# A change to a kernel

A Trainium2 kernel in raw Bass. Each change is traced through the code before it is run; then its result is given, and at the end why.

## The inputs

From the reference program:

~~~python
D_MODEL = 1024
BATCH = 1
SEQ = 256
DEPTH = 2
GRID_W = 64
CTX_LEN = 256
EPS = 1e-6
F32 = jnp.float32
MLA_HEADS = 4
MLA_Q_RANK = 256
MLA_KV_RANK = 128
MLA_NOPE = 64
MLA_ROPE = 32
MLA_V = 64
MLA_QK = MLA_NOPE + MLA_ROPE
Q_BLOCK = 128
ROPE_BASE = 10000.0
HG_HEADS = 4
HG_DK = 64
HG_DV = 64
ML_HEADS = 4
ML_DK = 64
ML_DV = 64
RT_HEADS = 4
RT_DK = 64
RT_DV = 64
CHUNK = 64
N_BRANCH = 4
BRANCH_W = 256
D_FF = 4 * D_MODEL
IN_SIZES = (
    MLA_Q_RANK, MLA_KV_RANK, MLA_ROPE,
    HG_HEADS * HG_DK, HG_HEADS * HG_DV, HG_HEADS * HG_DK, HG_HEADS * HG_DK, HG_HEADS * HG_DV,
    ML_HEADS * ML_DK, ML_HEADS * ML_DK, ML_HEADS * ML_DV, ML_HEADS * ML_DV, 4 * ML_HEADS,
    RT_HEADS * RT_DK, RT_HEADS * RT_DK, RT_HEADS * RT_DV, RT_HEADS * RT_DV,
    N_BRANCH * D_MODEL,
)
IN_WIDTH = sum(IN_SIZES)
kernel_name = 'hybrid_mla_hgrn2_mlstm_retention_dit'
~~~

The reference program's inputs, by name, type and shape:

~~~text
x: float32 [1, 256, 1024]
c: float32 [1, 1024]
ctx: float32 [1, 256, 1024]
c_ctx: float32 [1024]
w_mod: float32 [2, 1024, 6144]
b_mod: float32 [2, 6144]
norm1_g: float32 [2, 1024]
norm2_g: float32 [2, 1024]
w_in: float32 [2, 1024, 7856]
mla_qa_g: float32 [2, 256]
mla_kva_g: float32 [2, 128]
w_uq: float32 [2, 256, 384]
w_ukv: float32 [2, 128, 512]
mla_qn_g: float32 [2, 96]
mla_kn_g: float32 [2, 96]
hg_lb_raw: float32 [2, 256]
hg_norm_g: float32 [2, 64]
ml_gate_b: float32 [2, 16]
ml_norm_g: float32 [2, 64]
rt_decay_logit: float32 [2, 2, 4]
rt_norm_g: float32 [2, 64]
w_branch: float32 [2, 4, 256, 1024]
w_out: float32 [2, 1024, 1024]
w_ff1: float32 [2, 1024, 4096]
w_ff2: float32 [2, 4096, 1024]
~~~

## The kernel

This version passes the check below. Parts that the changes do not touch are left out, as marked.

~~~python
from contextlib import ExitStack
import concourse.bass as bass
from concourse import mybir
ALU = mybir.AluOpType
ACT = mybir.ActivationFunctionType
F32 = mybir.dt.float32
F32R = mybir.dt.float32r
BF16 = mybir.dt.bfloat16
U16 = mybir.dt.uint16
AX_X = mybir.AxisListType.X
P = 128
D = 1024
KD = D // P
LAT = 256
T = 512
DEPTH = 2
HEADS = 4
HD = 64
# ... lines 19 to 23 left out
MERGES = [(l, n, m) for l in range(DEPTH) for n in (2 - 1, 2, 3, 0) for m in range(KD)]
SLOTS = 3
SLOT = KD * 256 + 2 * 256
# ... lines 27 to 40 left out
class Signal:
    def __init__(self, sem, reached):
        self.sem, self.reached, self.count, self.events = sem, reached, 0, {}
    def up(self, event):
        self.count += 1
        self.events[event] = self.count
        return self.sem, 1
    def at(self, event):
        return self.sem, self.reached.get(event, 1)
def extra(l, stage, i):
# ... lines 51 to 71 stand in the diff
ML_FILL = (5, 6, 7)
def rt_fill(l, n):
    return (n,) if l == 0 else (2 * n, 2 * n + 1)
PARTED = [("in", n) for n in ("hff", "hfb", "hv", "hg", "mq", "mk", "mv", "mo", "rq", "rk", "rv", "rg")]
PARTED += [("gate", HG, j) for j in range(4)] + [("in", "kv"), ("in", "ql")]
PARTED += [("gate", n, j) for n in (ML, RT, MLA) for j in range(4)] + [("out", b) for b in range(4)]
VALUES = ("hv", "mv", "rv")
FF_STEPS = 4 * KD
def part_key(l, part):
    return (part[0], l) + part[1:]
def part_product(l, part):
    kind, j = part[0], part[-1]
    if kind == "in":
        return j, l, 3 if j in VALUES else 1
    return ("wo", l, 2 * j + 1) if kind == "out" else ("gt", l, part[1], 2 * j + 1)
# ... lines 87 to 93 left out
def ff_block(l, f):
    half, i = divmod(f, 2 * KD)
    return ("ff1", l, KD * half + i) if i < KD else ("ff2", l, i - KD, half)
# ... lines 97 to 101 left out
def weight_plan():
    plan = []
# ... lines 104 to 133 left out
def build(nc, io, reached):
    with ExitStack() as ctx:
        def sb(name, cols, dt=F32):
            return ctx.enter_context(nc.sbuf_tensor(name, [P, cols], dt))
        signals = {}
# ... lines 139 to 145 stand in the diff
        par = sb("par", 2 * NPAR)
        SQ = sb("SQ", 2 * T)[:, :].rearrange("p (a t) -> p a t", a=2)
        RS = sb("RS", 2 * T)[:, :].rearrange("p (a t) -> p a t", a=2)
        SG = sb("SG", 3 * T)[:, :].rearrange("p (a t) -> p a t", a=3)
        zero4 = sb("zero4", 4)[:, :]
        aroot = sb("aroot", 8 + 32)
        bsum = sb("bsum", 16)[:, :].rearrange("p (g x) -> p g x", g=2)
        broot = sb("broot", 16)[:, :].rearrange("p (g x) -> p g x", g=2)
        asum = sb("asum", 16)[:, :].rearrange("p (g x) -> p g x", g=2)
        lden = sb("lden", 16)
        cs = sb("cs", KD * 2)
        wide = sb("wide", KD * 46)[:, :].rearrange("p (k c) -> p k c", k=KD)
        mrow = sb("mrow", 256)[:, :]
        modt = sb("modt", 2 * 96)
        coef = sb("coef", 2 * 32)
# ... lines 161 to 171 stand in the diff
        OUT = OUT[:, :].rearrange("p (n j t) -> p n j t", n=2, j=2)
        PS = [ctx.enter_context(nc.psum_tensor(f"ps{b}", [P, T], F32)) for b in range(ROTATING + 2)]
        def unit(i, n=1):
            return arena[:, i * T:(i + n) * T]
        def tab(name, rows=P):
            a, b = TF[name]
            return tf[0:rows, a:b]
# ... lines 179 to 181 left out
        def prm(l, name, rows=P):
            a, b = PAR[name]
            return par[0:rows, l * NPAR + a:l * NPAR + b]
        csv = cs[:, :].rearrange("p (k s) -> p k s", k=KD)
        modv = modt[:, :].rearrange("p (l m s) -> p l m s", l=2, m=48)
        coefv = coef[:, :].rearrange("p (l w k s) -> p l w k s", l=2, w=2, k=KD)
# ... lines 188 to 191 left out
        def part(i, n):
# ... lines 193 to 214 left out
        LATE = unit(0, 4).rearrange("p (h t) -> p h t", h=HEADS)
# ... lines 216 to 219 left out
        PT = [unit(20, n).rearrange("p (h c t) -> p h c t", h=HEADS, c=n) for n in (4, 2)]
# ... lines 221 to 255 left out
        ACOS, ASIN = unit(27)[0:QK, 0:LAT], unit(27)[0:QK, LAT:T]
        AQL = unit(22, 2).rearrange("p (j t) -> p j t", j=2)
        AKV = unit(24)
        AV = unit(25, 2).rearrange("p (s f) -> p s f", s=4)
        AQ = unit(28, 4).rearrange("p (h t) -> p h t", h=HEADS)
        AK = unit(32, 4).rearrange("p (h t) -> p h t", h=HEADS)
        AP_ = [unit(36 + i) for i in range(4)]
        APT = [unit(i, 2).rearrange("p (s t) -> p s t", s=4) for i in (40, 42, 13, 15)]
        product = signal("product")
        loaded = [signal(f"loaded{i}") for i in range(SLOTS)]
        s_const = signal("constants_loaded")
        s_input = [signal(f"input_loaded{i}") for i in range(2)]
        s_masks = signal("masks_loaded")
        s_first = [signal(f"first_modulation_loaded{i}") for i in range(2 * FIRST)]
        s_rtab = signal("retention_tables_loaded")
# ... lines 271 to 276 stand in the diff
        s_nrm = signal("normed")
        s_h = signal("mixer_input")
        s_pa = signal("projected_scalar")
        s_pv = signal("projected_vector")
        s_hd = signal("hgrn_decayed")
# ... lines 282 to 310 left out
        plan = weight_plan()
        place = {key: n for n, key in enumerate(plan)}
        blocks_last = reached.get("block_last", {})
        new_last = {}
        frees = reached.get("frees", {})
        new_frees = {}
        banks = reached.get("banks", {})
# ... lines 318 to 325 stand in the diff
                return [(0, KD * (b - a), io["w_in"][l, :, KD * a:KD * b])] + last
            if kind == "gate":
                n, j = key[2], key[3]
                a = KD * (GATES0 + n * D + j * 256)
                return [(0, 2048, io["w_in"][l, :, a:a + 2048]),
                        (2048, 2560, io["w_branch"][l, :, (4 * n + j) * 512:(4 * n + j + 1) * 512])]
            if kind == "up":
                return [(0, 768, io["w_uq"][l]), (768, 1280, io["w_ukv"][l])]
            if kind == "out":
                return [(0, 2048, io["w_out"][l, :, key[2] * 2048:(key[2] + 1) * 2048])]
            if kind == "ff1":
                return [(0, 2048, io["w_ff1"][l, :, key[2] * 2048:(key[2] + 1) * 2048])]
            n = 2 * key[2] + key[3]
            return [(0, 2048, io["w_ff2"][l, :, n * 2048:(n + 1) * 2048])]
        slot_count = [0] * SLOTS
        ready = []
        for n, key in enumerate(plan):
            slot_count[n % SLOTS] += 16 * len(sources(key))
            ready.append(slot_count[n % SLOTS])
        def weights(pe, key, cols=None):
            n = place[key]
            pe.wait_ge(loaded[n % SLOTS].sem, ready[n])
            return ring[:, (n % SLOTS) * SLOT:(n % SLOTS + 1) * SLOT]
        FW, BW = slice(0, 64), slice(64, P)
# ... lines 350 to 362 left out
        def _(pe):
            turn = [0]
            holder = {}
            def bank(name, fixed=None):
                b = ROTATING + fixed if fixed is not None else turn[0] % ROTATING
                turn[0] += fixed is None
                before = holder.get(b)
# ... lines 370 to 381 left out
            def split(l, part):
                kind, c = part[0], 256
# ... lines 384 to 387 left out
            def parted(key, l, part, j, x_hi, x_lo, n, first=None, m=P):
# ... lines 389 to 391 left out
                for k in range(KD):
                    if j == 0 and k % 4 == 0:
                        pe.wait_ge(*s_ml.at(("w", l, part, k // 4)))
# ... lines 395 to 444 left out
            def modulation(key):
                pack = pack_of(key)
                i = key[2] - pack[1]
                w = weights(pe, key)[:, 0:2048].rearrange("p (k c) -> p k c", k=KD)
                ps = bank(("mrow", pack), fixed=1) if i == 0 else PS[ROTATING + 1]
                modulate_rows(ps, w, i, i == 0, key == pack_end(pack)).then_inc(*product.up(key))
                new_last[key] = key
            def modulation_columns(pack):
                n = pack[2]
                pe.wait_ge(*s_row.at(("row", pack)))
                ps = bank(("mcol", pack))
                for j in range(2):
                    last = pe.matmul(ps[:, j * 2 * n:(j + 1) * 2 * n], mrow[:, j * P:(j + 1) * P], tab("sel")[:, 0:2 * n],
                                     start=True, stop=True)
                last.then_inc(*product.up(("mcol", pack)))
            def first_rows(i):
                if i == 0:
                    pe.wait_ge(*s_sil.at("wide"))
                ps = bank(("mrow", i), fixed=-2 + i % 2)
                for x in range(2):
                    pe.wait_ge(s_first[2 * i + x].sem, 16)
# ... lines 466 to 498 left out
            def norm_sum(l, w):
                n = T if (w == 0 or l == 0) else LAT
                if l == 0 and w == 0:
                    ps = bank(("ss", l, w, 0), fixed=0)
                    pe.wait_ge(*s_sum.at(("sum", l, w, KD - 1)))
# ... lines 504 to 508 left out
                pe.wait_ge(*s_sum.at(("sum", l, w, KD - 2)))
# ... lines 510 to 616 left out
            def hgrn_values(l):
# ... lines 618 to 621 left out
                for j in range(2):
                    ps = bank(("o", HG, l, j), fixed=j)
                    for i in range(2 * rounds):
# ... lines 625 to 634 left out
                        blocks = [(PT[l][:, :, i, :], i), (XP1[:, :, other * P:(other + 1) * P], other)]
# ... lines 636 to 654 left out
            def mlstm_rows(l):
                pe.wait_ge(*s_lv.at(("before", l, 1, 3)))
# ... lines 657 to 688 left out
            def mlstm(l):
                nt = T if l == 0 else LAT
                pe.wait_ge(*s_lv.at(("rows", l)))
# ... lines 692 to 707 left out
            def mlstm_values(l, h):
                for d in range(2):
                    ps = bank(("lo", l, h, d))
                    pe.wait_ge(*s_lv.at(("prob", l, h, d)))
                    for g in range(2 if l == 0 else 1):
                        for i in range(2):
                            own = [s for s in range(2) if (s <= i if d == 0 else s >= i)]
                            blocks = [(4 + s if g else s, 2 * g + s) for s in own]
# ... lines 716 to 892 left out
            pe.wait_ge(s_const.sem, 16 * CONSTS)
            for l in range(DEPTH):
# ... lines 895 to 899 left out
                first_products(l)
                def fill(tiles):
                    for name, j in tiles:
                        proj(l, name, j)
                        if j == (1 if name in VALUES else 0):
# ... lines 905 to 912 stand in the diff
                for L in LEVELS:
                    hgrn_level(l, L)
                    fill(FILL[L])
                hgrn_cross(l)
                fill(FILL[128])
# ... lines 918 to 923 left out
                if l == 0:
                    modulation_columns(PACKS[0])
# ... lines 926 to 959 left out
                for b in range(4):
                    for j in range(2):
                        parted(("wo", l, 2 * b + j), l, ("out", b), j, A_HI, A_LO, nt,
                               "a" if b + j == 0 else None)
                        if l == 0 and b + j == 0:
                            modulation_columns(PACKS[2])
                    new_last[("out", l, b)] = ("wo", l, 2 * b + 1)
                norm_sum(l, 1)
                ff_first(l)
# ... lines 969 to 978 stand in the diff
                key = plan[n]
                if n >= SLOTS and blocks_last:
# ... lines 981 to 986 stand in the diff
                    sp.dma_start(ring[:, base + a:base + b], src).then_inc(loaded[n % SLOTS].sem, 16)
            sp.dma_start(csv, io["c"]).then_inc(s_const.sem, 16)
            sp.dma_start(par[:, :], io["params"]).then_inc(s_const.sem, 16)
            sp.dma_start(tf[:, :], io["tables"]).then_inc(s_const.sem, 16)
            for i in range(2):
                sp.dma_start(X[:, 4 * i:4 * i + 4], io["x"][:, 4 * i:4 * i + 4]).then_inc(s_input[i].sem, 16)
# ... lines 993 to 999 stand in the diff
            load_first(1)
            load_first(2)
            load_first(3)
            load(2)
            sp.dma_start(tb[:, :], io["tables16"]).then_inc(s_masks.sem, 16)
            for n in range(3, len(plan)):
                load(n)
                if plan[n][0] == "gate" and plan[n][2:] == (HG, 1):
                    l = plan[n][1]
# ... lines 1009 to 1014 stand in the diff
                        sp.dma_start(io["spill"][:, ks], X[:, ks, 0:LAT]).then_inc(s_spill[i].sem, 16)
                if plan[n][0] == "gate" and plan[n][2:] == (RT, 2):
                    l = plan[n][1]
                    sp.wait_ge(*s_og.at(("og", RT, l, 1)))
                    if l:
                        for i in range(2):
                            sp.wait_ge(s_spill[i].sem, 16)
                    sp.dma_start(XR[:, :, 0:LAT] if l else XR, io["spill"] if l else io["x"]).then_inc(s_xr.sem, 16)
                if plan[n][0] == "up":
                    sp.wait_ge(*s_og.at(("og", HG, plan[n][1], 1)))
                    sp.dma_start(unit(27)[0:QK], io["tables_mla"]).then_inc(s_atab.sem, 16)
            sp.wait_ge(*s_x.at(("x", DEPTH - 1, 1, KD - 1)))
            sp.dma_start(io["out"], X[:, :, 0:LAT]).then_inc(s_out.sem, 16)
            sp.wait_ge(s_out.sem, 16)
        @block.scalar
        def _(act):
            def square(l, w, k):
                n = T if (w == 0 or l == 0) else LAT
                if l == 0 and w == 0 and k % 4 == 0:
                    act.wait_ge(s_input[k // 4].sem, 16)
# ... lines 1035 to 1046 left out
            def norm(l, w):
# ... lines 1048 to 1063 left out
                for s in range(1 if l == 0 and w == 0 else n // LAT):
# ... lines 1065 to 1070 left out
                    act.activation(r, r, ACT.Exp, scale=-0.5).then_inc(*s_sq.up(("rt", l, w, s)))
# ... lines 1072 to 1076 left out
                for k in range(KD):
                    for s in range(n // LAT):
# ... lines 1079 to 1082 left out
                        a = slice(s * LAT, (s + 1) * LAT)
# ... lines 1084 to 1087 left out
                    if l == 0 and w == 0 and k % 2 == 0 and k // 2 + 1 < FIRST:
                        first_rows(k // 2 + 1)
            def first_rows(i):
                ps = read(act, ("mrow", i))
                freed(("mrow", i), "modulation_rows", ("row", i))
                if i >= 2:
# ... lines 1094 to 1099 stand in the diff
                    act.wait_ge(*product.at(("mcol", PACKS[PACKS.index(pack) - 1])))
                freed(("mrow", pack), "modulation_rows", ("row", pack))
                act.activation(mrow, PS[ROTATING + 1][:, 0:256], ACT.Copy).then_inc(*s_row.up(("row", pack)))
            def part_high(l, part):
# ... lines 1104 to 1109 stand in the diff
                h = KD * (b - a) // 2
                for x in range(2):
                    act.activation(hi[:, h * x:h * (x + 1)], raw[:, h * x:h * (x + 1)], ACT.Copy)\
                        .then_inc(*s_mh.up(("w", l, part, x)))
            def hgrn_halves(l):
                act.wait_ge(*s_hp.at(("pt", l, 32, 1, 1 - l)))
                for j in range(2 if l == 0 else 1):
                    for d, (rows, t) in enumerate(((FW, BW), (BW, FW))):
                        ps = read(act, ("hl", l, 64, d, j))
                        freed(("hl", l, 64, d, j), "hgrn_cross", ("x64", l, d, j))
                        o = PT[l][rows].rearrange("p h c t -> p (h c) t")[:, 8 * j:8 * j + 8, t]
                        act.activation(o, ps[rows, :].rearrange("p (x t) -> p x t", x=8), ACT.Copy)\
                            .then_inc(*s_hx.up(("x64", l, d, j)))
            def gate_high(l):
                raw = weights(act, ("in", l, "mo"))[:, 2048:2048 + KD * 16].rearrange("p (k c) -> p k c", k=KD)
# ... lines 1125 to 1129 left out
            def merged_high(l, ks):
                nt = T if l == 0 else LAT
                for k in ks:
                    act.wait_ge(*s_ma.at(("acc", l, MLA, k)))
                    act.activation(A_HI[:, k, 0:nt], ACC[:, k, 0:nt], ACT.Copy, scale=0.5).then_inc(*s_mh.up(("a", l, k)))
            def split_high(l, f):
                if f == 2:
                    act.wait_ge(*product.at(("wo", l, 5)))
# ... lines 1138 to 1203 left out
            def branch_features(n, l):
# ... lines 1205 to 1216 left out
                for j in range(2):
                    act.wait_ge(*s_oa.at(("oln", n, l, j)))
                    act.activation(RS[:, j, 0:nt], RS[:, j, 0:nt], ACT.Exp, scale=-0.5).then_inc(*s_oa.up(("ort", n, l, j)))
            def branch_tokens(l):
                rounds = range(2 if l == 0 else 1)
                act.wait_ge(*s_lp.at(("add", l, HEADS - 1)))
                for g in rounds:
                    src = LOT[:, 2 * g:2 * g + 2, :, :].rearrange("p s h f -> p (s h f)")
                    act.activation(SQ[:, g, :], src, ACT.Square).then_inc(*s_oa.up(("osq", ML, l, g)))
# ... lines 1226 to 1228 left out
                for g in rounds:
                    act.wait_ge(*s_ov.at(("sum", ML, l, g)))
                    act.activation(broot[:, g, :], bsum[:, g, :], ACT.Sqrt, bias=tab("eps"), scale=1.0 / HD)\
                        .then_inc(*s_oa.up(("ort", ML, l, g)))
            def merge(l, n, ms=range(KD)):
                nt = T if l == 0 else LAT
                for m in ms:
# ... lines 1236 to 1240 left out
                    if i >= 3:
                        before = MERGES[i - 3]
                        act.wait_ge(*(s_mv.at(("mp", *before)) if before[1] == HG else s_ma.at(("acc", *before))))
                    act.activation(SG[:, i % 3, 0:nt], ps[:, 0:nt], ACT.Tanh, scale=0.5).then_inc(*s_sg.up(("sg", l, n, m)))
                    if n == MLA and m >= 2:
                        merged_high(l, [m - 2])
            def log_sigmoid_parts(a, b, src):
                act.activation(a, src, ACT.Abs).then_inc(*s_la.up(("ls", "abs", act_step[0])))
                act.wait_ge(*s_la.at(("ls", "abs", act_step[0])))
                act.activation(a, a, ACT.Exp, scale=-1.0).then_inc(*s_la.up(("ls", "exp", act_step[0])))
# ... lines 1251 to 1267 left out
            def mlstm(l):
# ... lines 1269 to 1272 left out
                act.activation(EMT[:, 0:nt // P, :], ps[:, 0:nt // 2].rearrange("p (s g) -> p s g", g=64), ACT.Exp,
                               scale=-1.0).then_inc(*s_la.up(("em", l)))
# ... lines 1275 to 1285 left out
            def retention_decay(l, h):
                if h == 0:
                    act.wait_ge(s_rtab.sem, 16 * (l + 1))
                    act.wait_ge(*s_rv.at(("lgam", l)))
                for d, (far, e) in enumerate(((RADF, RD[h]), (RADB, RDB))):
                    if h and d:
                        act.wait_ge(*s_rp.at(("d", l, h - 1)))
                    act.activation(e, far, ACT.Exp, scale=lgam(l, d, h)).then_inc(*s_ra.up(("e", l, h, d)))
            def mla_keys(l):
# ... lines 1295 to 1298 left out
                act.activation(SQ[:, 0, :], ps[:, :], ACT.Square).then_inc(*s_aa.up(("kvsq", l)))
# ... lines 1300 to 1325 left out
            def mla_head_norms(l):
# ... lines 1327 to 1341 left out
                for x in range(2):
# ... lines 1343 to 1352 left out
                    for h in range(HEADS):
                        r = AP_[h][0:QK, 0:n]
                        act.wait_ge(*s_aa.at(("hln", l, x, h)))
                        act.activation(r, r, ACT.Exp, scale=-0.5).then_inc(*s_aa.up(("hrt", l, x, h)))
                merge(l, ML, [4])
            def mla_exp(l, h, g, n):
                w = T if g == 0 else LAT
                for i in range(2):
# ... lines 1361 to 1366 left out
                    act.activation(AP_[c][:, 0:w], ps[:, 0:w], ACT.Exp, bias=sm[:, 52 + c:53 + c], scale=QK ** -0.5,
                                   accum_out=asum[:, g, 4 * i + h:4 * i + h + 1]).then_inc(*s_aa.up(("exp", l, h, g, i)))
# ... lines 1369 to 1379 left out
            act.wait_ge(s_const.sem, 16 * CONSTS)
            act.wait_ge(*s_mod.at("zero"))
            act.activation(wide[:, :, 14:16], csv, ACT.Silu).then_inc(*s_sil.up("wide"))
            act.wait_ge(*s_mod.at("lbdiff"))
            act.activation(lbt[:, 4:8], lbt[:, 0:4], ACT.Sigmoid).then_inc(*s_sil.up("lb"))
            retention_decays()
            for l in range(DEPTH):
                nt = T if l == 0 else LAT
                norm(l, 0)
                part_high(l, ("in", "hq"))
                for name in ("hff", "hfb", "hq"):
                    for j in range(2):
                        evac(l, name, j)
                    if name == "hfb":
# ... lines 1394 to 1401 stand in the diff
                    evac(l, "hg", j)
                part_high(l, ("in", "mk"))
                for j in range(2):
                    evac(l, "mq", j)
                part_high(l, ("in", "mv"))
# ... lines 1407 to 1450 left out
                if l == 0:
                    modulation_rows(PACKS[2])
# ... lines 1453 to 1455 left out
                for f in range(FF_STEPS):
                    first = ff_block(l, f)[0] == "ff1"
                    if first:
                        hidden(l, 2 * ff_block(l, f)[2])
                    m = f - 3 * KD
                    if m > 0 and l + 1 < DEPTH:
                        square(l + 1, 0, m - 1)
                    if 0 < f and f + 2 < FF_STEPS:
# ... lines 1464 to 1471 stand in the diff
                n = T if (w == 0 or l == 0) else LAT
                if l == 0 and w == 0:
                    for k in range(1, KD):
                        sum_square(l, w, k)
                    for i in range(2):
                        dve.wait_ge(s_input[i].sem, 16)
# ... lines 1478 to 1480 left out
                raw = NR if w else ACC
# ... lines 1482 to 1499 left out
            def input_low(l, w, k):
# ... lines 1501 to 1503 left out
                if l and not w:
                    dve.wait_ge(s_spill[k // 6].sem, 16)
# ... lines 1506 to 1511 left out
            def sum_square(l, w, k):
                n = T if (w == 0 or l == 0) else LAT
                dve.wait_ge(*s_sq.at(("sq", l, w, k)))
                if k > 1:
                    dve.wait_ge(*s_sum.at(("sum", l, w, k - 1)))
                dve.tensor_tensor(ACC[:, 0, 0:n], ACC[:, 0, 0:n], ACC[:, k, 0:n], ALU.add)\
                    .then_inc(*s_sum.up(("sum", l, w, k)))
            def part_low(l, part):
# ... lines 1520 to 1524 left out
                for x in range(2):
                    c = slice(h * x, h * (x + 1))
                    dve.wait_ge(*s_mh.at(("w", l, part, x)))
                    dve.tensor_tensor(lo[:, c], raw[:, c], hi[:, c], ALU.subtract).then_inc(*s_ml.up(("w", l, part, x)))
# ... lines 1529 to 1555 left out
            def first_modulation(i):
                ps = read(dve, ("mcol", i))
                freed(("mcol", i), "modulation", ("first", i))
                m = modv[:, 0, 0:16, :].rearrange("p (x q j) s -> p q j x s", x=2, q=FIRST)[:, i]
                b = prm(0, "bmod")[:, 0:16].rearrange("p (x q j) -> p q j x", x=2, q=FIRST)[:, i]
                dve.tensor_tensor(m, ps[:, 0:8].rearrange("p (j x s) -> p j x s", j=2, x=2),
                                  b.unsqueeze(3).broadcast_to([P, 2, 2, 2]), ALU.add).then_inc(*s_mod.up(("first", i)))
                dve.wait_ge(*s_mod.at(("first", i)))
                k = slice(2 * i, 2 * i + 2)
                dve.scalar_tensor_tensor(out=coefv[:, 0, 0, k], in0=modv[:, 0, 8 + 2 * i:10 + 2 * i, :], scalar=1.0,
# ... lines 1566 to 1571 stand in the diff
                freed(("mcol", pack), "modulation", pack)
                m = slice(2 * b, 2 * b + 2 * n)
                dve.tensor_tensor(modv[:, l, m, :].rearrange("p (x j) s -> p j x s", j=2),
                                  ps[:, 0:4 * n].rearrange("p (j x s) -> p j x s", j=2, x=n),
                                  prm(l, "bmod")[:, m].rearrange("p (x j) -> p j x", j=2).unsqueeze(3).broadcast_to([P, 2, n, 2]),
                                  ALU.add).then_inc(*s_mod.up(pack))
                for w, scale in ((0, 4), (1, 16)):
                    if (l or w) and b <= scale < b + n:
                        dve.wait_ge(*s_mod.at(pack))
                        if pack[1] + n < scale + 4:
                            continue
                        dve.scalar_tensor_tensor(out=coefv[:, l, w], in0=modv[:, l, 24 * w + 8:24 * w + 16, :], scalar=1.0,
                                                 in1=prm(l, ("g1", "g2")[w]).unsqueeze(2).broadcast_to([P, KD, 2]),
                                                 op0=ALU.add, op1=ALU.mult).then_inc(*s_mod.up(("coef", l, w)))
                        dve.wait_ge(*s_mod.at(("coef", l, w)))
# ... lines 1587 to 1618 left out
            def hgrn_place(l, L):
                if L == 0:
                    if l == 0:
                        dve.wait_ge(s_masks.sem, 16)
# ... lines 1623 to 1645 left out
            def hgrn_decay0(l):
# ... lines 1647 to 1651 left out
                for queries, r, side in ((LATE, FW, "late"), (EARLY, BW, "early")):
                    q = queries[r, :, 0:nt]
                    dve.tensor_tensor(q, q, FT[r, :, 0:nt], ALU.mult).then_inc(*s_hd.up((side, l, 1)))
            def scale(tile, rows, t0, t1, L):
# ... lines 1656 to 1663 left out
            def gate_product(l, L):
# ... lines 1665 to 1668 left out
                dve.tensor_tensor(F_AT[2 * L], f[:, :, :, 0], f[:, :, :, 1], ALU.mult).then_inc(*s_hd.up(("gate", l, 2 * L)))
            def decay(l, L):
# ... lines 1671 to 1673 left out
                for tile, side in ((LATE, "late"), (EARLY, "early")):
                    dve.wait_ge(*s_hd.at((side, l, L)))
                    rows = slice(0, P) if l == 0 or L < 128 else FW if tile is LATE else BW
                    scale(tile, rows, 0, T if l == 0 else LAT, L).then_inc(*s_hd.up((side, l, 2 * L) if l == 0 or L < 128 else
                                                                                   ("lat" + side, l, 2 * L)))
            def context_decay(l, L):
                for tile, side, rows in ((LATE, "late", BW), (EARLY, "early", FW)):
                    if L > 1:
                        dve.wait_ge(*s_hd.at(("ctx" + side, l, L)))
                    scale(tile, rows, LAT, T, L).then_inc(*s_hd.up(("ctx" + side if L < 128 else side, l, 2 * L)))
# ... lines 1684 to 1700 left out
            def branch_tokens(l):
                rounds = range(2 if l == 0 else 1)
                for g in rounds:
                    dve.wait_ge(*s_oa.at(("osq", ML, l, g)))
                    dve.tensor_reduce(bsum[:, g, :], SQ[:, g, :].rearrange("p (x f) -> p x f", f=HD), AX_X, ALU.add)\
                        .then_inc(*s_ov.up(("sum", ML, l, g)))
# ... lines 1707 to 1740 left out
            def mlstm_gates(l):
# ... lines 1742 to 1752 left out
                for d, seq in ((0, (2, 3, 0, 1)), (1, (3, 2, 1, 0))):
                    dve.wait_ge(*s_lv.at(("logf", l)))
                    last = dve.tensor_copy(lbefore[:, seq[1], d, :], logf[:, seq[0], d, :])
                    for i in (1, 2):
                        last.then_inc(*s_lv.up(("before", l, d, i)))
                        dve.wait_ge(*s_lv.at(("before", l, d, i)))
                        last = dve.tensor_tensor(lbefore[:, seq[i + 1], d, :], lbefore[:, seq[i], d, :],
                                                 logf[:, seq[i], d, :], ALU.add)
                    last.then_inc(*s_lv.up(("before", l, d, 3)))
# ... lines 1762 to 1770 left out
            def mlstm_rows(l):
                rows = slice(0, 64)
# ... lines 1773 to 1775 left out
                dve.tensor_copy(SQ[rows, 0, :], ps[rows, :]).then_inc(*s_lv.up(("grow", l)))
                dve.wait_ge(*s_lv.at(("grow", l)))
                dve.memset(RS[rows, 0, :], 0.0).then_inc(*s_lv.up(("mz", l)))
# ... lines 1779 to 1789 left out
                dve.tensor_tensor(RS[rows, 1, :], ps[rows, :], RS[rows, 0, :], ALU.add).then_inc(*s_lv.up(("rows", l)))
# ... lines 1791 to 1816 left out
            def mlstm_out(l, h):
                n = 4 if l == 0 else 2
                for d in range(2):
# ... lines 1820 to 1834 left out
                    else:
                        if h >= 2:
                            dve.wait_ge(*s_lp.at(("add", l, h - 2)))
# ... lines 1838 to 1846 left out
            def retention_turn(l):
                for x, src in enumerate((RQ, RK)):
                    ps = read(dve, ("rr", l, x))
                    freed(("rr", l, x), "retention_vector", ("sin", l, x))
                    dve.wait_ge(s_rtab.sem, 16 * (l + 1))
                    tmp = unit(20).rearrange("p (j t) -> p j t", j=2)
                    v = src[:, :, 0:LAT]
                    dve.tensor_tensor(tmp, ps[:, :].rearrange("p (j t) -> p j t", j=2),
                                      RSIN.unsqueeze(1).broadcast_to([P, 2, LAT]), ALU.mult).then_inc(*s_rv.up(("sin", l, x)))
# ... lines 1856 to 1858 left out
                    dve.tensor_tensor(v, v, tmp, ALU.add).then_inc(*s_rv.up(("rot", l, x)))
                    dve.wait_ge(*s_rv.at(("rot", l, x)))
            def retention_probs(l, j):
                for b in range(3 if l == 0 else 2):
                    for h in (2 * j, 2 * j + 1):
# ... lines 1864 to 1867 left out
                        dve.scalar_tensor_tensor(out=RPTS[h][b], in0=ps[:, :], scalar=HD ** -0.5,
                                                 in1=RD[h][:, 512 * (b % 2):512 * (b % 2) + 512],
                                                 op0=ALU.mult, op1=ALU.mult).then_inc(*s_rv.up(("prob", l, h, b)))
# ... lines 1871 to 1880 left out
            def mla_latents(l):
# ... lines 1882 to 1891 left out
                dve.scalar_tensor_tensor(out=AKV, in0=AKV, scalar=prm(l, "kva"), in1=ps[:, :],
                                         op0=ALU.mult, op1=ALU.mult).then_inc(*s_av.up(("kvn", l)))
# ... lines 1894 to 1911 left out
            def mla_head_norms(l):
                nt = T if l == 0 else LAT
                merge(l, ML, [2, 3])
                for x in range(2):
                    src = (AQ, AK)[x]
                    n = nt if x == 0 else T
                    for h in range(HEADS):
                        dve.wait_ge(*s_aa.at(("hrt", l, x, h)))
                        dve.scalar_tensor_tensor(out=src[0:QK, h, 0:n], in0=src[0:QK, h, 0:n],
                                                 scalar=prm(l, ("qn", "kn")[x], QK), in1=AP_[h][0:QK, 0:n],
                                                 op0=ALU.mult, op1=ALU.mult).then_inc(*s_av.up(("hn", l, x, h)))
                merge(l, ML, [4])
            def mla_turn(l, x, j):
# ... lines 1925 to 1927 left out
                dve.wait_ge(s_atab.sem, 16 * (l + 1))
# ... lines 1929 to 1936 left out
                dve.tensor_tensor(v, v, tmp, ALU.add).then_inc(*s_av.up(("rope", l, x, j)))
# ... lines 1938 to 1947 left out
            def residual(l, product_key, event):
                nt = T if l == 0 else LAT
                _, _, w, m = event
# ... lines 1951 to 1966 left out
            dve.memset(zero4, 0.0).then_inc(*s_mod.up("zero"))
            dve.wait_ge(s_const.sem, 16 * CONSTS)
            dve.wait_ge(*s_mod.at("zero"))
            dve.tensor_tensor(lbt[:, 0:4], prm(1, "lb"), prm(0, "lb"), ALU.subtract).then_inc(*s_mod.up("lbdiff"))
            for l in range(DEPTH):
                dve.tensor_copy(sm[:, 8 * l:8 * l + 8], prm(l, "dec")).then_inc(*s_rv.up(("deccopy", l)))
            dve.wait_ge(*s_sil.at("lb"))
            dve.tensor_scalar(lbt[:, 8:12], zero4, -1.0, 1.0, ALU.mult, ALU.add)
            dve.tensor_scalar(lbt[:, 12:16], lbt[:, 4:8], -1.0, 1.0, ALU.mult, ALU.add).then_inc(*s_mod.up("oml"))
            dve.wait_ge(*s_mod.at("oml"))
            for l in range(DEPTH):
                nt = T if l == 0 else LAT
                norm(l, 0)
                if l == 0:
                    retention_decays()
                part_low(l, ("in", "hq"))
                if l:
                    hgrn_gates(l, "hff", EARLY, FW)
# ... lines 1985 to 1991 stand in the diff
                hgrn_place(l, 0)
                hgrn_decay0(l)
                part_low(l, ("in", "mq"))
                for L in LEVELS:
                    gate_product(l, L)
# ... lines 1997 to 2051 left out
                for m in range(KD):
                    if m in (0, 2, 4):
                        part_low(l, ("out", 1 + m // 2))
                    if m == 0:
                        dve.wait_ge(s_xr.sem, 16 * (l + 1))
# ... lines 2057 to 2069 left out
                for f in range(FF_STEPS):
                    kind, _, b, *half = ff_block(l, f)
                    if kind == "ff1":
# ... lines 2073 to 2075 left out
                    if kind == "ff1":
                        hidden(l, 2 * b + 1)
                    else:
                        if f == FF_STEPS - 1 and l + 1 < DEPTH:
                            part_low(l + 1, ("in", "hff"))
                            part_low(l + 1, ("in", "hfb"))
                        if half[0]:
                            dve.wait_ge(*s_x.at(("half", l, 1, b)))
                        if half[0] and b == KD - 1 and l + 1 < DEPTH:
                            sum_square(l + 1, 0, b - 1)
# ... lines 2086 to 2093 stand in the diff
                nt = T if l == 0 else LAT
                for m in ms:
                    pool.wait_ge(*s_mv.at(("mp", l, n, m)))
                    before = MERGES[MERGES.index((l, n, m)) - KD]
                    if before[1] != HG:
                        pool.wait_ge(*s_ma.at(("acc", *before)))
                    pool.tensor_tensor(ACC[:, m, 0:nt], ACC[:, m, 0:nt], SG[:, MERGES.index((l, n, m)) % 3, 0:nt], ALU.add)\
                        .then_inc(*s_ma.up(("acc", l, n, m)))
            def hidden(l, m):
# ... lines 2103 to 2107 left out
                pool.tensor_tensor(SG[:, m % 3, 0:nt], r, r, ALU.mult).then_inc(*s_fp.up(("sq", l, m)))
            def mlstm(l):
                for h in range(HEADS):
                    for d in range(2):
                        pool.wait_ge(*s_la.at(("exp", l, h, d)))
                        m = tabb(("mf", "mb")[d]).rearrange("p (s t) -> p s t", s=2)
                        parts = (0, 4) if l == 0 else (0,)
# ... lines 2115 to 2121 left out
            def add(l, h):
# ... lines 2123 to 2125 left out
                pool.tensor_tensor(o, o, LTMP[:, h % 2, 0:n * HD].rearrange("p (s f) -> p s f", f=HD), ALU.add)\
                    .then_inc(*s_lp.up(("add", l, h)))
            def retention_decay(l, h):
# ... lines 2129 to 2133 left out
                pool.tensor_tensor(RD[h], RD[h], RDB, ALU.add).then_inc(*s_rp.up(("d", l, h)))
            pool.wait_ge(s_masks.sem, 16)
# ... lines 2136 to 2199 left out
def kernel(x, c, ctx, c_ctx, w_mod, b_mod, norm1_g, norm2_g, w_in, mla_qa_g, mla_kva_g, w_uq, w_ukv,
# ... lines 2201 to 2207 left out
    def blocks(w, kt, spans):
        w = np.asarray(w).reshape(kt, P, -1)
        return np.concatenate([w[:, :, a:b].transpose(1, 0, 2).reshape(P, -1) for a, b in spans], 1)
    def even(n, w=256):
        return [(a, a + w) for a in range(0, n, w)]
    def layers(f):
        return np.ascontiguousarray(np.stack([f(l) for l in range(DEPTH)]))
# ... lines 2215 to 2217 left out
    for l in range(DEPTH):
# ... lines 2219 to 2224 left out
        def both(v):
            return np.tile(np.asarray(v).reshape(-1, HD).T, (2, 1))
        put("g1", cols(norm1_g[l]))
        put("g2", cols(norm2_g[l]))
        put("bmod", cols(b_mod[l]))
        put("qa", cols(mla_qa_g[l]))
        put("kva", cols(mla_kva_g[l]))
        put("qn", np.asarray(mla_qn_g[l])[:, None])
        put("kn", np.asarray(mla_kn_g[l])[:, None])
# ... lines 2234 to 2236 left out
        put("lb", both(hg_lb_raw[l]))
        put("gb", np.tile(np.asarray(ml_gate_b[l])[None], (P, 1)))
        put("dec", np.tile(np.asarray(rt_decay_logit[l]).reshape(1, 8), (P, 1)))
    tokens = np.concatenate([np.asarray(x)[0], np.asarray(ctx)[0]], 0)
    arrays = {
# ... lines 2242 to 2248 stand in the diff
        "w_branch": layers(lambda l: np.concatenate([blocks(w_branch[l][n], 2, even(D)) for n in range(4)], 1)),
        "w_out": layers(lambda l: blocks(w_out[l], KD, even(D))),
        "w_ff1": layers(lambda l: blocks(w_ff1[l], KD, even(4 * D))),
        "w_ff2": layers(lambda l: np.concatenate(
            [blocks(np.asarray(w_ff2[l])[b * 2048:(b + 1) * 2048], 16, [(m * P, (m + 1) * P)])
# ... lines 2254 to 2257 left out
    def program(reached):
        nc = bacc.Bacc("TRN2", target_bir_lowering=False, num_devices=1, dynamic_dma_scratch_size=1024)
        io = {n: nc.dram_tensor(f"in_{n}", a.shape, mb.dt.from_np(a.dtype), kind="ExternalInput").ap()
              for n, a in arrays.items()}
        io["out"] = nc.dram_tensor("out_0", (P, KD, LAT), mb.dt.float32, kind="ExternalOutput").ap()
        io["spill"] = nc.dram_tensor("spilled_rows", (P, KD, LAT), mb.dt.float32, kind="Internal").ap()
# ... lines 2264 to 2271 left out
~~~

## The check

Each version is built for the chip and then run in the instruction-level simulator with its race detector on. The run must end, and the outputs must be finite and agree with the reference within bounds. A version can fail by a data race, a semaphore race, a deadlock, NaN or inf, wrong values, a read of memory that it has not written, or a refusal by the build. The simulator fills memory that was never written with NaN and refuses most reads of bytes that still belong to an earlier tile. The race detector takes semaphore waits and drains, with what follows from them, as order. Queue order serves between TensorE's matmuls and transposes, except in the row-tile case below; on another engine it does not order a compute instruction's write after an earlier compute instruction's read, whatever the distance. It also counts as data races, when nothing orders them, two engines on one PSUM bank and 32-partition quadrant, reads included; two matmuls from different row tiles of one tiling mode into one bank and quadrant; and two Pool instructions in which different Q7 cores both read or both write the same 16 partitions, the cores being counted from each operand's start partition. A wait on an engine's compute instruction covers its earlier compute instructions. Most reads of SBUF or PSUM bytes last written under another tensor's name are refused, padding included.

## Change 1, to the kernel above

~~~diff
--- before.py
+++ after.py
@@ -51,21 +51,23 @@
     if l:
         return []
     if stage == "ff":
-        j = i - 4 - (i - 4) // 7
-        return [("mod", 0, 20 + i)] if i < 4 else [("mod", 1, j)] if (i - 4) % 7 != 6 else []
+        return [("mod",) + DOTS[i]] if i < len(DOTS) else []
     if stage == "in":
         return [("mod", 0, 8 + IN_EXTRA.index(i))] if i in IN_EXTRA else []
     n, j = i
     return [("mod", 0, {HG: 12, MLA: 16}[n] + j)] if n in (HG, MLA) else []
 IN_EXTRA = ("hq", "hv", "rq", "rk")
-PACKS = [(0, 8, 4), (0, 12, 4), (0, 16, 4), (0, 20, 4), (1, 0, 8), (1, 8, 8), (1, 16, 8)]
+PACKS = [(0, 8, 4), (0, 12, 4), (0, 16, 4)]
+DOTS = [(0, b) for b in range(20, 24)] + [(1, b) for b in range(24)]
+SUMS = {(0, 23): (0, 20, 4), (1, 7): (1, 0, 8), (1, 15): (1, 8, 8), (1, 23): (1, 16, 8)}
+def dot_sides(l, b):
+    return 2 if l == 0 or b < 8 else 1
 def pack_of(key):
     _, l, b = key
     return next(p for p in PACKS if p[0] == l and p[1] <= b < p[1] + p[2])
 def pack_end(pack):
     l, b, n = pack
     return "mod", l, b + n - 1
-FF_PACKS = {4: PACKS[3], 13: PACKS[4], 22: PACKS[5]}
 FIRST = 4
 FIRST_TILES = [(name, j) for name in ("hff", "hfb") for j in range(2)]
 HG_FILL = [(2, 3), (4, 5), (6,), (7,)]
@@ -139,7 +141,7 @@
         def signal(name):
             signals[name] = Signal(ctx.enter_context(nc.semaphore(name)), reached.get(name, {}))
             return signals[name]
-        whi = [sb(f"whi{i}", KD * 256, F32R)[:, :] for i in range(2)]
+        whi = [sb("whi0", KD * 256, F32R)[:, :]]
         tf = sb("tf", NTF)
         tb = sb("tb", NTB, BF16)
         pair_mask = tb[:, TB["pair"][0]:TB["pair"][1]].bitcast(U16)
@@ -161,11 +163,14 @@
         lbt = sb("lbt", 16)
         small = sb("small", 256)
         sm = sb("sm", 64)
+        dotted = SQ.rearrange("p a t -> p (a t)")
         with ExitStack() as shared:
-            H, OUT, ACC, arena, X, ring = [shared.enter_context(nc.sbuf_tensor(name, [P, units * T], F32))
+            H, OUT, ACC, arena, X, ring, crow = [shared.enter_context(nc.sbuf_tensor(name, [P, units * T], F32))
                                   for name, units in (("H", KD), ("OUT", 4), ("ACC", KD), ("arena", 45), ("X", KD),
-                                                      ("ring", SLOTS * SLOT // T))]
-        parts = ctx.enter_context(nc.sbuf_tensor("parts", [P, (3 * KD + 4 + 45 + SLOTS * SLOT // T) * T], F32R))
+                                                      ("ring", SLOTS * SLOT // T), ("crow", 4))]
+        parts = ctx.enter_context(nc.sbuf_tensor("parts", [P, (3 * KD + 4 + 45 + SLOTS * SLOT // T + 4) * T], F32R))
+        whi.append(parts[:, 88 * T:92 * T])
+        crow = crow[:, :].rearrange("p (s k) -> p s k", s=2)
         X = X[:, :].rearrange("p (k t) -> p k t", k=KD)
         H = H[:, :].rearrange("p (k t) -> p k t", k=KD)
         ACC = ACC[:, :].rearrange("p (k t) -> p k t", k=KD)
@@ -271,6 +276,8 @@
         s_atab = signal("mla_tables_loaded")
         s_row = signal("modulation_rows")
         s_mod = signal("modulation")
+        s_crow = signal("condition_rows_loaded")
+        s_dot = signal("modulation_products")
         s_sil = signal("conditions")
         s_sq = signal("squares")
         s_sum = signal("squares_summed")
@@ -318,8 +325,11 @@
         new_banks = {}
         def sources(key):
             kind, l = key[0], key[1]
+            if kind == "mod" and key[1:] in DOTS:
+                n = DOTS.index(key[1:])
+                return [(0, 2048, io["w_mod_rows"][:, n * 2048:(n + 1) * 2048])]
             if kind == "mod":
-                return [(0, 2048, io["w_mod"][l, :, key[2] * 2048:(key[2] + 1) * 2048])]
+                return [(0, 2048, io["w_mod"][:, key[2] * 2048:(key[2] + 1) * 2048])]
             if kind == "in":
                 a, b = IN_COLS[key[2]]
                 last = [(2048, 2048 + KD * 16, io["w_in"][l, :, KD * b:KD * (b + 16)])] if key[2] == "mo" else []
@@ -905,8 +915,6 @@
                             for key in extra(l, "in", name):
                                 modulation(key)
                 fill([("hq", 0), ("hq", 1)])
-                if l:
-                    modulation_columns(PACKS[6])
                 fill([("hv", j) for j in range(4)])
                 hgrn_self(l)
                 fill(FILL[0])
@@ -969,10 +977,6 @@
                 for f in range(1, FF_STEPS):
                     if f > 1:
                         ff_multiply(l, f)
-                    if f - 1 in FF_PACKS and l == 0:
-                        modulation_columns(FF_PACKS[f - 1])
-                    for key in extra(l, "ff", f - 1) if f else []:
-                        modulation(key)
         @block.sync
         def _(sp):
             def load(n):
@@ -981,6 +985,8 @@
                     last = blocks_last[plan[n - SLOTS]]
                     before = plan[n - SLOTS]
                     user = s_wlo if before[0] in ("ff1", "ff2") and last[0] in range(DEPTH) else product
+                    if before[1:] in DOTS:
+                        user = s_dot
                     sp.wait_ge(*user.at(last))
                 base = (n % SLOTS) * SLOT
                 for a, b, src in sources(key):
@@ -993,7 +999,7 @@
             def load_first(i):
                 for x in range(2):
                     a = (i + FIRST * x) * 2048
-                    sp.dma_start(unit(4 * (2 * i + x), 4), io["w_mod"][0, :, a:a + 2048]).then_inc(s_first[2 * i + x].sem, 16)
+                    sp.dma_start(unit(4 * (2 * i + x), 4), io["w_mod"][:, a:a + 2048]).then_inc(s_first[2 * i + x].sem, 16)
             load_first(0)
             load(0)
             load(1)
@@ -1009,6 +1015,9 @@
                     sp.wait_ge(*product.at(("o", HG, l, 1)))
                     sp.wait_ge(*s_hd.at(("early", l, 256)))
                     sp.dma_start(RTAB, io["tables_rt"]).then_inc(s_rtab.sem, 16)
+                if plan[n] == ff_block(0, 2):
+                    sp.wait_ge(*product.at(("wo", 0, KD - 1)))
+                    sp.dma_start(crow, io["c_rows"]).then_inc(s_crow.sem, 16)
                 if plan[n] == ("in", 1, "hq"):
                     for i, ks in enumerate((slice(0, 6), slice(6, KD))):
                         sp.wait_ge(*s_x.at(("x", 0, 1, ks.stop - 1)))
@@ -1094,6 +1103,9 @@
                     act.wait_ge(*product.at(("mcol", i - 2)))
                 act.activation(SQ[:, 0, 256 * (i % 2):256 * (i % 2) + 256], ps[:, 0:256], ACT.Copy)\
                     .then_inc(*s_row.up(("row", i)))
+            def condition_rows():
+                act.wait_ge(s_crow.sem, 16)
+                act.activation(crow, crow, ACT.Silu).then_inc(*s_sil.up("rows"))
             def modulation_rows(pack):
                 act.wait_ge(*product.at(pack_end(pack)))
                 if PACKS.index(pack):
@@ -1104,6 +1116,8 @@
                 before = before_part(l, part) if part in PARTED else None
                 if before:
                     act.wait_ge(*product.at(before))
+                if (l, part) == (1, PARTED[1]):
+                    act.wait_ge(*s_dot.at(("mod",) + DOTS[-1]))
                 raw = weights(act, part_key(l, part))
                 hi = high_of(part)
                 a, b = IN_COLS[part[1]] if part[0] == "in" else (0, 256)
@@ -1394,8 +1408,6 @@
                         act.preload_act_table(ACT.Silu)
                     if name == "hff":
                         part_high(l, ("in", "hv"))
-                        if l:
-                            modulation_rows(PACKS[6])
                 part_high(l, ("in", "hg"))
                 part_high(l, ("in", "mq"))
                 for j in range(2):
@@ -1464,8 +1476,8 @@
                         split_high(l, f + 2)
                     if first:
                         hidden(l, 2 * ff_block(l, f)[2] + 1)
-                    if f in FF_PACKS and l == 0:
-                        modulation_rows(FF_PACKS[f])
+                    if l == 0 and f == 0:
+                        condition_rows()
         @block.vector
         def _(dve):
             def norm(l, w):
@@ -1566,6 +1578,42 @@
                                          in1=prm(0, "g1")[:, k].unsqueeze(2).broadcast_to([P, 2, 2]),
                                          op0=ALU.add, op1=ALU.mult).then_inc(*s_mod.up(("coef", 0, 0, i)))
                 dve.wait_ge(*s_mod.at(("coef", 0, 0, i)))
+            def dot(key):
+                _, l, b = key
+                if (l, b) == DOTS[0]:
+                    dve.wait_ge(*s_sil.at("rows"))
+                w = weights(dve, key)[:, 0:2048].rearrange("p (j k) -> p j k", j=2)
+                sides = dot_sides(l, b)
+                for j in range(2):
+                    for s in range(sides):
+                        if s + 1 < sides and (l, b, j) != DOTS[0] + (0,):
+                            dve.wait_ge(*s_dot.at(("scratch", l, b, 0) if j else
+                                                  ("scratch",) + DOTS[DOTS.index((l, b)) - 1] + (1,)))
+                        last = dve.scalar_tensor_tensor(out=w[:, j, :] if s + 1 == sides else dotted,
+                                                        in0=w[:, j, :], scalar=1.0, in1=crow[:, s, :],
+                                                        op0=ALU.mult, op1=ALU.mult,
+                                                        accum_out=modv[:, l, 2 * b + j, s:s + 1])
+                        if s + 1 < sides:
+                            last.then_inc(*s_dot.up(("scratch", l, b, j)))
+                last.then_inc(*s_dot.up(key))
+                new_last[key] = key
+                if (l, b) in SUMS:
+                    dot_sums(*SUMS[l, b])
+            def dot_sums(l, b, n):
+                sides = dot_sides(l, b)
+                dve.wait_ge(*s_dot.at(("mod", l, b + n - 1)))
+                m = slice(2 * b, 2 * b + 2 * n)
+                dve.tensor_tensor(modv[:, l, m, 0:sides], modv[:, l, m, 0:sides],
+                                  prm(l, "bmod")[:, m].unsqueeze(2).broadcast_to([P, 2 * n, sides]), ALU.add)\
+                    .then_inc(*s_mod.up(("sum", l, b)))
+                dve.wait_ge(*s_mod.at(("sum", l, b)))
+                for w, scale in ((0, 4), (1, 16)):
+                    if l and b <= scale < b + n:
+                        dve.scalar_tensor_tensor(out=coefv[:, l, w, :, 0:sides],
+                                                 in0=modv[:, l, 24 * w + 8:24 * w + 16, 0:sides], scalar=1.0,
+                                                 in1=prm(l, ("g1", "g2")[w]).unsqueeze(2).broadcast_to([P, KD, sides]),
+                                                 op0=ALU.add, op1=ALU.mult).then_inc(*s_mod.up(("coef", l, w)))
+                        dve.wait_ge(*s_mod.at(("coef", l, w)))
             def modulation(pack):
                 l, b, n = pack
                 ps = read(dve, ("mcol", pack))
@@ -1985,7 +2033,6 @@
                 part_low(l, ("in", "hv"))
                 if l:
                     hgrn_gates(l, "hfb", LATE, BW)
-                    modulation(PACKS[6])
                 part_low(l, ("in", "hg"))
                 for j in range(4):
                     evac(l, "hv", j)
@@ -2086,8 +2133,8 @@
                         residual(l, ("f2", l, b, half[0]), (("half", "x")[half[0]], l, 1, b))
                         if half[0] and 1 < b < KD - 1 and l + 1 < DEPTH:
                             sum_square(l + 1, 0, b - 1)
-                    if f - 1 in FF_PACKS and l == 0:
-                        modulation(FF_PACKS[f - 1])
+                    for key in extra(l, "ff", f - 1) if f else []:
+                        dot(key)
         @block.gpsimd
         def _(pool):
             def merge(l, n, ms=range(KD)):
@@ -2242,7 +2289,11 @@
         "x": np.ascontiguousarray(tokens.T.reshape(KD, P, T).transpose(1, 0, 2)),
         "c": np.ascontiguousarray(np.stack([np.asarray(c)[0], np.asarray(c_ctx)], -1).reshape(KD, P, 2).transpose(1, 0, 2)),
         "params": params,
-        "w_mod": layers(lambda l: blocks(w_mod[l], KD, even(6 * D))),
+        "w_mod": np.ascontiguousarray(blocks(np.asarray(w_mod[0])[:, 0:20 * 256], KD, even(20 * 256))),
+        "w_mod_rows": np.ascontiguousarray(np.concatenate(
+            [np.asarray(w_mod[l])[:, b * 256:(b + 1) * 256].T.reshape(2, P, D).transpose(1, 0, 2).reshape(P, -1)
+             for l, b in DOTS], 1)),
+        "c_rows": np.ascontiguousarray(np.tile(np.stack([np.asarray(c)[0], np.asarray(c_ctx)])[None], (P, 1, 1))),
         "w_in": layers(lambda l: blocks(w_in[l], KD, spans)),
         "w_uq": layers(lambda l: blocks(w_uq[l], 2, [(0, HEADS * QK)])),
         "w_ukv": layers(lambda l: np.asarray(w_ukv[l])),
~~~

### Trace

1. The hunks, in order.
 - Constants: `extra` for "ff" now hands out `DOTS`, 28 keys. `PACKS` shrinks to three, `SUMS` and `dot_sides` arrive, and `FF_PACKS` goes.
 - SBUF: `whi[1]` becomes `parts[:, 88*T:92*T]`. `crow` (4 units) joins the shared list, and `dotted` views SQ.
 - Signals: `s_crow` and `s_dot`.
 - `sources`: DOTS keys read `w_mod_rows`; `w_mod` loses its layer axis.
 - PE: `modulation_columns(PACKS[6])` goes, and so do the feed-forward modulations.
 - SP: `load` picks `s_dot` for some slots, `load_first` is reindexed, and a crow DMA is added.
 - : `condition_rows` is added, `part_high` gets one more wait, and the pack evacuations for `PACKS[6]` and `FF_PACKS` are removed.
 - DVE: `dot` and `dot_sums` replace `modulation` in the feed-forward.
 - Host: `w_mod`, `w_mod_rows` and `c_rows`.

2. Does the overlay line up? SLOT = 8*256 + 512 = 2560, and 3*2560/512 = 15 units. H 8 + OUT 4 + ACC 8 + arena 45 + X 8 + ring 15 = 88, so crow starts at unit 88 and `parts` has 24+4+45+15+4 = 92. `whi[1]` covers 2048 columns, as does crow (2 x 1024). One 2048-column buffer is exchanged for another, so space hardly moves.

3. Do the layouts agree? `w_mod_rows` puts column 256b + 128j + p of layer l on partition p as [j, k], with k in natural order. `c_rows` holds [s, k] on every partition. The accumulator target `modv[:, l, 2*b+j, s:s+1]` is column 2b+j, the column that the old pack formula and `bmod` use. DOTS has 4+24 = 28 entries; (0,20) gives n = 0 and (1,23) gives n = 27, ending at 28*2048. `w_mod` keeps 20 blocks of layer 0, and layer 0 keys below 20 alone reach it. The values agree.

4. Who writes crow before it is read? The DMA follows `sp.wait_ge(*product.at(("wo", 0, KD - 1)))`. PARTED has 12+4+2+12+4 = 34 entries, so if `high_of` alternates the two buffers, ("out", 3) at index 33 uses `whi[1]`, and wo 7 is its last product. `condition_rows` waits for 16 on `s_crow`, rewrites crow under the same name, and the first dot waits for "rows". The next use printed for hfb waits `s_dot.at(("mod",) + DOTS[-1])`. The body of `high_of` is left out; on the printed lines this use is ordered.

5. Could the crow DMA deadlock? It comes after the load of `ff_block(0, 2)`. If the plan is ff0, ff1, dot0, ff2, that load waits for ff0's release only. If it is ff0, dot0, ff1, dot1, ff2, the load waits for dot0, which waits for crow. `weight_plan` is left out. The PE loop handled extra f-1 in its trip f, after `ff_first`, which fits the first order, so no deadlock can be claimed.

6. Now `dot` for its first key, ("mod", 0, 20), with sides = 2. In trip j=0, s=0, `s + 1 == sides` is false, so out is `dotted`, in0 is `w[:, 0, :]`, and the instruction increments `s_dot` with ("scratch", 0, 20, 0). No scratch wait precedes it, because (l, b, j) is the first. In trip j=0, s=1 the condition `if s + 1 < sides and ...` is false, so there is no wait. Here out is `w[:, 0, :]`: this instruction writes the 1024 columns that the s=0 instruction reads.

7. Is that write ordered after the earlier read? The two are adjacent on the Vector engine. The only wait for ("scratch", 0, 20, 0) stands before j=1, s=0, after the write has been issued. The check says that queue order does not order a write after an earlier read on this engine, whatever the distance. The Trainium skill page on VectorE mentions a DRAIN after each operation but warns that it does not make same-engine dependencies through memory safe; in any case no explicit drain instruction is printed. The second instruction's own in-place read and write is one elementwise stream and is harmless. The pair s=0 read, s=1 write stays unordered.

8. Do other trips repeat it? For j=1, s=0 waits scratch 0 and reads `w[:, 1, :]`; s=1 writes `w[:, 1, :]` with no wait. Key (0,21): s=0 waits ("scratch", 0, 20, 1), which closes the write after write on `dotted`, and s=1 again writes unguarded. From (1,8) on, sides is 1, so each half-slot is touched by one in-place instruction. The unguarded pair thus occurs for 12 keys, twice each.

9. Are the slots released properly? `if before[1:] in DOTS: user = s_dot` does not test the kind. ("out", 1, 0)[1:] is (1, 0), which is in DOTS, and ("ff1", 1, x)[1:] is (1, x) for x = 0..15. For ("out", 1, 0) the last user is ("wo", 1, 1), which `s_dot` never records, so `reached.get(event, 1)` yields 1. `s_dot` passed 1 in layer 0, so this wait is already met. The load three places later can overwrite the slot while ACT, DVE or PE still uses it. That is a second unordered access, in layer 1, and the same ring semaphore could also be raised early there.

10. Is `dot_sums` ordered? It waits for ("mod", l, b+n-1), which covers the earlier Vector accumulator writes, then adds the bias and waits for "sum". The scale tests hit (1,0,8) at 4 and (1,16,8) at 16. At 16 the slice 32..39 lies within 32..47, and at 4 the slice 8..15 lies within 0..15. Layer 1, w=1 uses one side only, matching LAT tokens. Nothing fails here.

11. Forecast. Step 7 is met first, at the first dot of layer 0's feed-forward, on every schedule, since no wait lies between the read and the write. Step 9 is a later race of the same class, with a semaphore race possible beside it. The deadlock of step 5 rests on an unseen order. A data race on the ring slot is expected.

Verdict before the run: it fails with a data race (chance of passing: 4 in 100).

### Result

The version failed with a data race.

~~~text
RaceCondition: Single-core race (core 0)
WRITE(ring) without proper synchronization with prior op READ(parts) which is PE instruction #6744, but this WRITE is only synchronized with PE instructions through #6741. The current op is SDMA packets on HWDGE queue of SP (qSPDynamicHW) engines 0,1,2,3,4,5,6,7,8,9,10,11,12,13,14,15 (#202 on engine 0).
Prior Instruction I-7950 :  PE Matmult out=[dt.float32@ps4_set:[[512, 128], [1, 256]]] in=[dt.float32r@parts_set+22528:[[47104, 128], [1, 256]], dt.float32r@parts_set+42496:[[47104, 128], [1, 128]]] start_tensor_calc=False stop_tensor_calc=False tile_size=(128, 128) tile_position=(0, 0) 
Current Instruction I-10220 :  SP DMACopy wait:S[modulation_products]>=1 out=[dt.float32@ring_set+5120:[[7680, 128], [1, 2048]]] in=[dt.float32@in_w_out_set+1054720:[[8192, 128], [1, 2048]]] queue=qSPDynamicHW mode=Copy oob_is_err=True cce_op=AluOpType.bypass single_packet=False ant_dge_precooked=True  update:S[loaded2]+=16
~~~

## Trying a fix

Step 9 found this fault. DMA I-10220 loads ("out", 1, 3) into slot 2 at ring+5120, waiting only for modulation_products>=1. PE #6744 reads the same bytes as parts+42496; the wait covers PE only through #6741. The kind test also mends ("ff1", 1, x).

~~~diff
--- before.py
+++ after.py
@@ -986,5 +986,5 @@
                     before = plan[n - SLOTS]
                     user = s_wlo if before[0] in ("ff1", "ff2") and last[0] in range(DEPTH) else product
-                    if before[1:] in DOTS:
+                    if before[0] == "mod" and before[1:] in DOTS:
                         user = s_dot
                     sp.wait_ge(*user.at(last))
~~~

Only ("mod", l, b) slots now wait on s_dot. For ("out", 1, 0) the load waits for the product of ("wo", 1, 1) again, and ("ff1", 1, x) returns to s_wlo or product, as before the change. No buffer or semaphore is added. The run got past layer 0's dots without reporting the pair of step 7. The remaining risk is a later fault in layer 1 that this early load hid. Chance of passing: 87 in 100.

The patched version passed the check.

The pass confirms that naming the kind closes the race and that no later fault that the check finds hid behind it; the patched version was not run on a chip. One sentence of the try is wrong: the wait for `modulation_products>=1` is not what covers PE through #6741. The first dot of layer 0 raises that count, long before the layer 1 product that #6744 belongs to, so the cover through #6741 comes from other waits, and this wait adds nothing for the slot. The patch cures the fault: slots of `"mod"` keys in `DOTS` still wait on `s_dot`, and the others get back the wait they had. It gives up nothing of the change, and no other printed place needs mending for the check. That `("ff1", 1, x)` needed the repair was not tested alone.

## Why change 1 failed

The rule is that a slot is refilled only after its last reader, through a wait that this reader's completion must precede; it follows from the code and the message. Before the change `user` stayed `product` for this key, and that protected the slot. A chip is exposed too: the Trainium skill's overview page calls unsynchronised concurrent access to the same memory a real hazard, and the DMA can replace weights still being multiplied.

The trace in hindsight. The forecast named the right class from a wrong first cause: step 11 put step 7 ahead, while step 9, ranked second, states the reported fault, down to the wait value 1.

Step 7's "stays unordered" was not reported, and step 11's "is met first, at the first dot of layer 0's feed-forward, on every schedule" is refuted for the check. The patched version keeps both `scalar_tensor_tensor` trips unchanged and passes, and the race reported was in layer 1. Step 8's count of 12 keys is right, but its repeats of the pair were not reported either. Step 7 also stretched the skill page's DRAIN warning, which concerns a read after a write on one engine, not a write after a read. The printed lines show nothing that orders that pair, and the runs do not settle a chip's behaviour there.

Steps 4 and 5 rested on left-out lines; the pass settles both for the simulator: no race on `whi[1]`, no deadlock. Step 9's early rise of the ring semaphore was a guess, and neither run reported it.

To carry over. When a release wait is chosen by matching part of a key, run every kind of key through the test, and check that the chosen signal raises the awaited event, since a default of 1 hides a missing one.
